# A change to a kernel

A Trainium2 kernel in Tile. Each change is traced through the code before it is run; then its result is given, and at the end why.

## The inputs

From the reference program:

~~~python
D_MODEL = 1024
BATCH = 1
SEQ = 1024
DEPTH = 1
GRID_W = 64
CTX_LEN = 256
D_SSD = D_MODEL
SSD_HEADDIM = 64
SSD_HEADS = D_SSD // SSD_HEADDIM
SSD_GROUPS = 4
SSD_HEADS_PER_GROUP = SSD_HEADS // SSD_GROUPS
SSD_STATE = 128
CONV_W = 5
CHUNK = 128
CONV_DIM = D_SSD + 2 * SSD_GROUPS * SSD_STATE
D_FOURIER = D_MODEL // 2
FOURIER_GROUPS = 4
FOURIER_CH = D_FOURIER // FOURIER_GROUPS
D_MIX = D_SSD + D_FOURIER
D_PROJ = D_SSD + CONV_DIM + 2 * SSD_HEADS + D_FOURIER
N_EXPERT_GROUPS = 4
EXPERTS_PER_GROUP = 8
N_EXPERTS = N_EXPERT_GROUPS * EXPERTS_PER_GROUP
TOP_K_INNER = 2
D_EXPERT = D_MODEL // 2
EXPERT_BLOCK = 128
EPS = 1e-6
kernel_name = 'hybrid_ssd_fourier_hmoe_dit_block'
_drawn_inputs = setup_inputs
def setup_inputs(seed: int = 0) -> dict:
    key = jax.random.key(seed)
    ks = jax.random.split(key, 26)
    f32 = jnp.float32
    def nrm(k, shape, scale):
        return jax.random.normal(k, shape, f32) * scale
    def gain(k, shape):
        return 1.0 + 0.05 * jax.random.normal(k, shape, f32)
    dt0 = jnp.exp(jax.random.uniform(ks[10], (DEPTH, 2, SSD_HEADS), f32,
                                     math.log(1e-3), math.log(1e-1)))
    dt_bias = dt0 + jnp.log(-jnp.expm1(-dt0))
    a_log = jnp.log(jax.random.uniform(ks[11], (DEPTH, 2, SSD_HEADS), f32, 1.0, 16.0))
    return {
        'x': nrm(ks[0], (BATCH, SEQ, D_MODEL), 1.0),
        'c': nrm(ks[1], (BATCH, D_MODEL), 1.0),
        'ctx': nrm(ks[2], (BATCH, CTX_LEN, D_MODEL), 1.0),
        'c_ctx': nrm(ks[3], (D_MODEL,), 1.0),
        'w_mod': nrm(ks[4], (DEPTH, D_MODEL, 6 * D_MODEL), D_MODEL ** -0.5),
        'b_mod': nrm(ks[5], (DEPTH, 6 * D_MODEL), 0.02),
        'norm1': gain(ks[6], (DEPTH, D_MODEL)),
        'w_in': nrm(ks[7], (DEPTH, D_MODEL, D_PROJ), D_MODEL ** -0.5),
        'conv_w': nrm(ks[8], (DEPTH, CONV_W, CONV_DIM), CONV_W ** -0.5),
        'conv_b': nrm(ks[9], (DEPTH, CONV_DIM), 0.02),
        'dt_bias': dt_bias,
        'a_log': a_log,
        'd_skip': gain(ks[12], (DEPTH, SSD_HEADS)),
        'ssd_norm': gain(ks[13], (DEPTH, D_SSD)),
        'w_four': nrm(ks[14], (DEPTH, FOURIER_GROUPS, FOURIER_CH, FOURIER_CH), FOURIER_CH ** -0.5),
        'w_out': nrm(ks[15], (DEPTH, D_MIX, D_MODEL), D_MIX ** -0.5),
        'norm2': gain(ks[16], (DEPTH, D_MODEL)),
        'w_rg': nrm(ks[17], (DEPTH, D_MODEL, N_EXPERT_GROUPS), D_MODEL ** -0.5),
        'b_rg': nrm(ks[18], (DEPTH, N_EXPERT_GROUPS), 0.01),
        'w_re': nrm(ks[19], (DEPTH, N_EXPERT_GROUPS, D_MODEL, EXPERTS_PER_GROUP), D_MODEL ** -0.5),
        'b_re': nrm(ks[20], (DEPTH, N_EXPERT_GROUPS, EXPERTS_PER_GROUP), 0.01),
        'w_eg': nrm(ks[21], (DEPTH, N_EXPERTS, D_MODEL, D_EXPERT), D_MODEL ** -0.5),
        'w_eu': nrm(ks[22], (DEPTH, N_EXPERTS, D_MODEL, D_EXPERT), D_MODEL ** -0.5),
        'w_ed': nrm(ks[23], (DEPTH, N_EXPERTS, D_EXPERT, D_MODEL), D_EXPERT ** -0.5),
        'final_norm': gain(ks[24], (D_MODEL,)),
    }
def setup_inputs(seed=0):
    import zlib
    import numpy as np
    out = dict(_drawn_inputs(seed))
    spreads = {}
    factors = {'d_skip': 5.047, 'b_rg': 3.161, 'b_re': 3.959}
    for name, (base, spread) in spreads.items():
        noise = np.random.default_rng([zlib.crc32(name.encode()), seed]).standard_normal(out[name].shape)
        drawn = base * np.exp(spread * noise) if base else spread * noise
        out[name] = jnp.asarray(drawn.astype(out[name].dtype))
    for name, factor in factors.items():
        out[name] = (out[name] * factor).astype(out[name].dtype)
    return out
~~~

## The kernel

This version passes the check below. Parts that the changes do not touch are left out, as marked.

~~~python
import itertools
from contextlib import ExitStack
import concourse.bass as bass
import concourse.tile as tile
from concourse import mybir
from concourse._compat import with_exitstack
F32 = mybir.dt.float32
F32R = mybir.dt.float32r
I32 = mybir.dt.int32
AF = mybir.ActivationFunctionType
ALU = mybir.AluOpType
AX = mybir.AxisListType
PSUM = bass.MemoryType.PSUM
DRAM = bass.MemoryType.DRAM
P = 128
D = 1024
KT = D // P
L = 1024
LC = 256
NQ = (L + LC) // P
NLAT = L // P
EPS = 1e-6
COL_XS, COL_B, COL_C, COL_DT, COL_F = 1024, 2048, 2560, 3072, 3104
NE = 32
K0 = 2
NFIX = 3
BIG = (3, 4, 5, 0, 6, 7, 1, 8, 2)
FEW = (2,) * 9
LAST = (9, 10, 11)
ROWS = [128] * 8 + [96] * 4 + [64] * 12 + [32] * 6 + [128] * K0
TWO = (64, 32)
NX = 20
NRAW = 12
NPRE = (10, 12)
AHEAD = 2
NSPL = 4
XBUFS = {"xe": 5, "ae": 5}
TINY = 1.0e-37
@with_exitstack
def block_kernel(ctx: ExitStack, tc: tile.TileContext, A):
    nc = tc.nc
    V, S, G, T = nc.vector, nc.scalar, nc.gpsimd, nc.tensor
    const = ctx.enter_context(tc.tile_pool(name="const", bufs=1))
    ps = ctx.enter_context(tc.tile_pool(name="ps", bufs=8, space=PSUM))
    dram = ctx.enter_context(tc.tile_pool(name="dram", bufs=1, space=DRAM))
    def bank(shape=(P, 512)):
        t = ps.tile([P, 512], F32, name="bank", tag="bank")
        return t[: shape[0], : shape[1]]
    def row_ap(ap, n, parts=P):
        return bass.AP(tensor=ap.tensor, offset=ap.offset, ap=[[0, parts], [1, n]])
# ... lines 51 to 54 left out
    rows = begin.enter_context(tc.tile_pool(name="rows", bufs=1, side="right"))
# ... lines 56 to 59 left out
    ident = identr.bitcast(F32)
# ... lines 61 to 68 left out
    for nm, n in (("norm1", 8), ("ssd_norm", 8), ("conv_b", 16), ("conv_w", 80), ("b_mod", 16)):
        src = A[nm]
# ... lines 71 to 73 left out
    cols = const.tile([P, 144], F32, name="cols")
# ... lines 75 to 95 left out
    ones = const.tile([P, P], F32, name="ones")
# ... lines 97 to 132 left out
    yb = dram.tile([2 * L, D], F32, name="yb")
    def load_w():
        if nload[0] == len(order):
            return
        col, n = order[nload[0]]
# ... lines 138 to 156 left out
    def proj(out, w, n, hhi, hlo, t0, t1, step=KT):
# ... lines 158 to 184 left out
    def weave(*parts):
        parts = [[iter(g), w, 0.0] for g, w in parts]
# ... lines 187 to 198 left out
    def mod_slices(slices):
# ... lines 200 to 209 left out
        def finish(s, acc):
            pt = bank((P, 4))
            for i in range(4):
                T.matmul(pt[:, i:i + 1], acc[:, i * P:(i + 1) * P], ones[:, 0:1], start=True, stop=True)
            cs = slice(4 * s, 4 * s + 4)
            V.tensor_add(mcols[:, cs], pt, bcols[:, cs])
            if s in (4, 5):
                V.scalar_tensor_tensor(mcols[:, cs], mcols[:, cs], 1.0, bcols[:, 4 * s + 16:4 * s + 20],
                                       op0=ALU.add, op1=ALU.mult)
# ... lines 219 to 277 left out
        pt = bank((P, len(qs) * P))
# ... lines 279 to 283 left out
        S.activation(dhi, pt, AF.Identity, bias=bmod[:, j, k:k + 1], scale=amod[:, j, k:k + 1])
# ... lines 285 to 331 left out
    for _ in mod_cols(1):
# ... lines 333 to 339 left out
        pt = bank()
# ... lines 341 to 352 left out
    def latent_h():
        for hf in range(2):
# ... lines 355 to 358 left out
            for k in range(KT):
                if hf == 0 and k == 4:
                    norm_in(6, NQ)
                ts = slice(hf * 512, (hf + 1) * 512)
# ... lines 363 to 367 left out
        pt = bank((P, LC))
# ... lines 369 to 391 left out
    def dt_path(dp):
# ... lines 393 to 403 left out
        W = NQ * 32
        pt = bank((P, W))
# ... lines 406 to 411 left out
        ex = dp.tile([P, W], F32, name="dt_e")
        S.activation(ex, v, AF.Abs)
        S.activation(ex, ex, AF.Exp, scale=-1.0)
# ... lines 415 to 427 left out
        V.scalar_tensor_tensor(acc, acc, 2.0, sr, op0=ALU.add, op1=ALU.mult)
# ... lines 429 to 434 left out
        cs, tot = bank((P, W)), bank((P, W))
# ... lines 436 to 466 left out
    def context_states(cw):
        prev = None
        def finish(g, pss):
            h0 = cw.tile([P, 2, 256], F32, name="h0c")
            for d in range(2):
                V.tensor_mul(hv(h0[:, d, :]), hv(pss[0][:, d * 256:(d + 1) * 256]),
                             hb(dec[:, d, 1 if d == 0 else 0, 4 * g:4 * g + 4]))
                V.tensor_add(h0[:, d, :], h0[:, d, :], pss[1][:, d * 256:(d + 1) * 256])
            nc.sync.dma_start(H0_d[:, g], h0)
# ... lines 476 to 492 left out
    def proj_group(g, st):
        st["xs"] = [ga.tile([P, L], F32, name=f"xsT{m}", bufs=2) for m in range(2)]
        st["C"] = ga.tile([P, L], F32, name="CT", bufs=2)
        todo = []
        for col, key in zip(group_cols(g), ("x0", "x1", "B", "C")):
# ... lines 498 to 600 left out
    def ssd_group(g, st):
# ... lines 602 to 620 left out
        def step(dst, src, d, c):
            pt = bank((P, 256))
            T.matmul(pt, tok[:, c, 256:384], xds.pop((d, c)), start=True, stop=True)
            V.tensor_mul(hv(dst), hv(src), hb(dec[:, d, c + 2, h4]))
            V.tensor_add(dst, dst, pt)
            return 0.43
# ... lines 627 to 659 left out
        def off(c):
            po = bank()
# ... lines 662 to 676 left out
        def gate(j, m):
            pt = bank()
            for i in range(4):
                T.transpose(pt[:, i * P:(i + 1) * P], tok[:, j * 4 + i, m * P:(m + 1) * P], ident)
            ts = slice(j * 512, (j + 1) * 512)
            yt = wk.tile([P, 512], F32, name="yt")
            V.scalar_tensor_tensor(yt, st["xs"][m][:, ts], dsk[:, 2 * g + m:2 * g + m + 1], pt, op0=ALU.mult,
                                   op1=ALU.add)
            V.tensor_mul(yt, yt, st["z"][m][:, ts])
            nc.sync.dma_start(gy_d[2 * g + m, :, ts], yt)
            return 0.43
        last = NLAT - 1
# ... lines 689 to 692 left out
        for i in range(last):
# ... lines 694 to 696 left out
            yield step(Hs[:, c - 1, :], hbwd(c), 1, c)
# ... lines 698 to 705 left out
        for c in range(NLAT):
            yield off(c)
            if c < last:
                if c + 1 < last:
                    scale_x(0, c + 1)
                yield step(Hs[:, c, :], hf[-1], 0, c)
                hf.append(Hs[:, c, :])
# ... lines 713 to 730 left out
    sts = [dict() for _ in range(4)]
# ... lines 732 to 735 left out
    ga = ga_ctx.enter_context(tc.tile_pool(name="ga", bufs=1, side="right"))
    dtc = ctx.enter_context(ExitStack())
    dp = dtc.enter_context(tc.tile_pool(name="dtp", bufs=1))
# ... lines 739 to 744 left out
    for g in range(4):
        nxt, w = [proj_z(g, sts[g])], 2
        if g < 3:
            nxt.append(proj_group(g + 1, sts[g + 1]))
# ... lines 749 to 756 left out
    late = ctx.enter_context(tc.tile_pool(name="late", bufs=1))
    g2row = late.tile([P, D], F32, name="g2row")
    NTAB = NE + NFIX + NX
    gate_t = late.tile([P, NTAB], F32, name="gate_t")
    tabs = late.tile([P, 2 * NE], F32, name="tabs")
    idx_t = late.tile([P, NTAB], I32, name="idx_t")
    idx_x = late.tile([P, NTAB], I32, name="idx_x")
    perm = late.tile([1, NE], I32, name="perm")
    first = late.tile([1, K0], I32, name="first")
    noe = late.tile([1, NX + 1], I32, name="noe")
    iot = late.tile([P, NE], F32, name="iot")
    nc.scalar.dma_start(iot, A["k_iota"])
    iotp = late.tile([P, P], F32, name="iotp")
    nc.scalar.dma_start(iotp, A["k_iotp"])
    sid = late.tile([P, 2, 2 * NLAT], F32, name="sid")
    nc.scalar.dma_start(sid, A["k_tok"])
    oh = late.tile([P, NLAT, 2, NE], F32, name="oh")
    posj = late.tile([P, NLAT, 2], F32, name="posj")
    gates = late.tile([P, NLAT, 2], F32, name="gates")
    base = late.tile([P, NLAT + 1, NE], F32, name="base")
    moe_ctx = ctx.enter_context(ExitStack())
    raw_pool = moe_ctx.enter_context(tc.tile_pool(name="raw", bufs=1))
    places_free = list(range(NRAW))
    def new_raw(shape, dt=F32):
        n = places_free.pop(0)
        return n, raw_pool.tile(shape, dt, name="e_raw", tag=f"e_raw{n}")
# ... lines 783 to 786 left out
    xb = dram.tile([L, D], F32, name="xb")
    hb2 = dram.tile([L, D], F32, name="hb2")
    wo = [new_raw([P, 2, 2, 512], F32R)[1] for _ in range(NRAW)]
    places_free.extend(range(NRAW))
    wo_raw = {}
    def load_wo(j, pool, tag, bufs, eng):
        n, k2 = j // 6, j % 6 * 2
        wo_raw[j] = pool.tile([P, 2, 512], F32, name="wo_raw", tag=tag, bufs=bufs)
        eng.dma_start(wo_raw[j], A["w_out"][0, k2 * P:(k2 + 2) * P, n * 512:(n + 1) * 512]
# ... lines 796 to 807 left out
    def tokens(g):
        edge, pab = specs.pop(g)
        ft = fo.tile([P, L], F32, name="ft", bufs=2)
        pa, pb, pn = bank(), bank(), bank((P, 1))
        for s, pt in enumerate((pa, pb)):
# ... lines 813 to 822 left out
        T.matmul(pn, edge[:, 0, :], ones[0:1, 0:1], start=False, stop=True)
# ... lines 824 to 831 left out
    mh, reds, rss, x1s, x1Ts, sq2s, parts, acc = {}, {}, {}, {}, {}, {}, {}, {}
    def split_mix(src, c, n, pool):
        mlo = pool.tile([P, n, P], F32R, name=f"mlo{n}")
        mx = mlo.bitcast(F32)
        nc.sync.dma_start(mx, src[:, :, c * P:(c + 1) * P].rearrange("k p t -> p k t"))
# ... lines 837 to 847 left out
    def prep_rs(c):
        pr = bank((P, 1))
        T.matmul(pr, reds.pop(c), ones[:, 0:1], start=True, stop=True)
        rss[c] = opl.tile([P, 1], F32, name="rs")
        rsqrt_mean(rss[c], pr, D, 4 * EPS, opl)
# ... lines 853 to 885 left out
    xgp = moe_ctx.enter_context(tc.tile_pool(name="xgp", bufs=1, side="right"))
    xgs = [xgp.tile([P, D], F32, name=f"xg{i}") for i in range(2)]
    op = phase2.enter_context(tc.tile_pool(name="op", bufs=1, side="right"))
    ow = phase2.enter_context(tc.tile_pool(name="ow", bufs=2, side="right"))
    wr = op.tile([P, KT, 36], F32, name="wr")
    nc.sync.dma_start(wr[:, :, 0:4], A["w_rg"][0].rearrange("(k p) g -> p k g", p=P))
    for g in range(4):
        nc.sync.dma_start(wr[:, :, 4 + 8 * g:12 + 8 * g], A["w_re"][0, g].rearrange("(k p) e -> p k e", p=P))
    br = op.tile([P, 36], F32, name="br")
    nc.sync.dma_start(br[:, 0:4], row_ap(A["b_rg"], 4))
    nc.sync.dma_start(br[:, 4:36], row_ap(A["b_re"], 32))
    def prep_four(c):
        split_mix(four_d, c, 4, ow)
        x1s[c] = ow.tile([P, D], F32, name="x1", bufs=3)
# ... lines 900 to 907 left out
    for j, nm in ((0, "g1row"), (2, "a2row"), (1, "s2row")):
        row[j] = op.tile([P, D], F32, name=nm)
        with tc.issue_after(last_load.ins):
            nc.sync.dma_start(row[j], mod_d[j:j + 1, :].to_broadcast([P, D]))
    g1row, s2row, a2row = row[0], row[1], row[2]
    mcol = mcols[:, 8:24]
    wra = op.tile([P, KT, 36], F32, name="wra")
    def router_weights():
        V.tensor_tensor(wra, wr, mcol[:, 8:16, None].to_broadcast([P, KT, 36]), op=ALU.mult)
        pt = bank((P, 36))
        for k in range(KT):
            T.matmul(pt, mcol[:, k:k + 1].to_broadcast([P, P]), wr[:, k, :], start=(k == 0), stop=(k == KT - 1))
        V.tensor_add(br, br, pt)
    strict = op.tile([P, P], F32, name="strict")
    V.tensor_sub(strict, tri[:, 0, :], ident)
    V.memset(base[:, 0, :], 0.0)
    for t in xgs:
        G.memset(t, 0.0)
    def mix_in(c, cs, t):
        V.tensor_mul(t, t, g1row[:, cs])
        V.tensor_add(x1s[c][:, cs], x1s[c][:, cs], t)
    MT = 0.65
    def product(units):
        for c, n, part in units:
            if (c, 8) in mh:
                parts[c] = mh.pop((c, 8)) + mh.pop((c, 4))
                sq2s[c] = ow.tile([P, 2], F32, name="sq2", bufs=3)
            ks = range(8, 12) if part else range(0, 8)
            pt = acc[n, part] = bank()
            if (c, n, part) == (NLAT - 1, 1, 1):
                t = ow.tile([P, 512], F32, name="mixt")
                V.tensor_scalar_mul(t, acc[n, 0], rss[c])
                mix_in(c, slice(n * 512, (n + 1) * 512), t)
            for k in ks:
                w = wo[6 * n + k // 2]
                T.matmul(pt, parts[c][k][0], w[:, 0, k % 2], start=(k == ks[0]), stop=False)
                T.matmul(pt, parts[c][k][0], w[:, 1, k % 2], start=False, stop=False)
                T.matmul(pt, parts[c][k][1], w[:, 0, k % 2], start=False, stop=(k == ks[-1]))
                yield MT
            if part:
                cs = slice(n * 512, (n + 1) * 512)
                t = ow.tile([P, 512], F32, name="mixt")
                if (c, n, part) == (NLAT - 1, 1, 1):
                    for i in range(2):
                        ci = slice(n * 512 + i * 256, n * 512 + (i + 1) * 256)
# ... lines 953 to 955 left out
                else:
                    S.activation(t, acc[n, 0], AF.Copy, scale=rss[c])
                    V.tensor_add(t, t, pt)
                    mix_in(c, cs, t)
                S.activation(t, x1s[c][:, cs], AF.Square, accum_out=sq2s[c][:, n:n + 1])
    def second_norm(c):
        ts = slice(c * P, (c + 1) * P)
        x1, sq2 = x1s[c], sq2s[c]
        nc.sync.dma_start(xb[ts, :], x1)
        V.tensor_add(sq2[:, 0:1], sq2[:, 0:1], sq2[:, 1:2])
        rsqrt_mean(sq2[:, 1:2], sq2[:, 0:1], D, EPS, ow)
    def second_mod(c):
        ts = slice(c * P, (c + 1) * P)
        x1, sq2 = x1s[c], sq2s[c]
        h2 = ow.tile([P, D], F32, name="h2", bufs=1)
        V.scalar_tensor_tensor(h2, x1, sq2[:, 1:2], a2row, op0=ALU.mult, op1=ALU.mult)
        h2p = ow.tile([P, D], F32, name="h2p", bufs=1)
        (V if c < NLAT - 1 else G).tensor_tensor(h2p.rearrange("t (k p) -> t p k", p=P),
                                                 h2.rearrange("t (p k) -> t p k", p=P),
                                                 s2row.rearrange("t (p k) -> t p k", p=P), op=ALU.add)
        nc.sync.dma_start(hb2[ts, :], h2p)
    def turn(c, halves=(0, 1)):
        if 0 in halves:
            x1Ts[c] = ow.tile([P, KT, P], F32, name="x1T")
        for j in halves:
            pt = bank()
            for i in range(4):
                k = j * 4 + i
                T.transpose(pt[:, i * P:(i + 1) * P], x1s[c][:, k * P:(k + 1) * P], ident)
            S.activation(x1Ts[c][:, j * 4:(j + 1) * 4, :].rearrange("p k t -> p (k t)"), pt, AF.Copy)
    lgp, lgs, boths, slotp = {}, {}, {}, {}
    def router(c, halves=(0, 1)):
        if 0 in halves:
            lgp[c] = bank((P, 36))
        pt = lgp[c]
        for j in halves:
            for k in range(4 * j, 4 * j + 4):
                T.matmul(pt, x1Ts[c][:, k, :], wra[:, k, :], start=(k == 0), stop=(k == KT - 1))
# ... lines 994 to 1007 left out
        V.tensor_reduce(m, vals, axis=AX.X, op=ALU.max)
        t = rt(n, name + "_t")
        V.tensor_tensor(t, vals, bc(m, n), op=ALU.is_lt)
        V.scalar_tensor_tensor(t, t, 64.0, io(n), op0=ALU.mult, op1=ALU.add)
        ix = rt(1, name + "_i")
        V.tensor_reduce(ix, t, axis=AX.X, op=ALU.min)
        return m, ix
    def token_rows(cs):
        V.tensor_scalar(idx_x[:, cs], idx_t[:, cs], 4 * L - 1 - L, None, op0=ALU.bitwise_and)
    def route(r):
        c0 = 2 * r
        lg = lgs.pop(r)
# ... lines 1020 to 1025 left out
        V.tensor_reduce(pg, eg, axis=AX.X, op=ALU.add)
        V.reciprocal(pg, pg)
        og = rt(4, "og")
        V.tensor_tensor(og, io(4), bc(ig, 4), op=ALU.is_equal)
# ... lines 1030 to 1038 left out
        V.tensor_tensor(o1, io(8), bc(i1, 8), op=ALU.is_equal)
# ... lines 1040 to 1044 left out
        V.tensor_tensor(o2, io(8), bc(i2, 8), op=ALU.is_equal)
        zs = rt(1, "zs")
        V.tensor_reduce(zs, es, axis=AX.X, op=ALU.add)
        V.reciprocal(zs, zs)
        V.tensor_tensor(es, es, bc(zs, 8), op=ALU.mult)
        pj = rt(2, "pj")
        st8 = rt(8, "st8")
        for j, o in enumerate((o1, o2)):
# ... lines 1053 to 1055 left out
        V.tensor_reduce(ps2, pj, axis=AX.X, op=ALU.add)
        V.reciprocal(ps2, ps2)
        V.tensor_tensor(ps2, ps2, pg, op=ALU.mult)
        V.tensor_tensor(gates[:, c0:c0 + 2, :], pj, bc(ps2, 2), op=ALU.mult)
        eid = rt(2, "eid")
        for j, ix in enumerate((i1, i2)):
            V.scalar_tensor_tensor(eid[:, :, j:j + 1], ig, 8.0, ix, op0=ALU.mult, op1=ALU.add)
        ohr = oh[:, c0:c0 + 2]
        for j in range(2):
            V.tensor_tensor(ohr[:, :, j, :], io(NE), bc(eid[:, :, j:j + 1], NE), op=ALU.is_equal)
# ... lines 1066 to 1068 left out
    def places(r):
        c0 = 2 * r
        ohr = oh[:, c0:c0 + 2]
        bothf = boths.pop(r).rearrange("p c e -> p (c e)")
        pp = bank((P, 4 * NE))
        T.matmul(pp[:, 0:2 * NE], strict, bothf, start=True, stop=True)
        T.matmul(pp[:, 2 * NE:], ones, bothf, start=True, stop=True)
# ... lines 1076 to 1088 left out
        for i in range(2):
            for j in range(2):
                V.tensor_scalar(ohs[:, i, j], iotp, posj[:, c0 + i, j:j + 1], None, op0=ALU.is_equal)
        slotp[r] = ohs, rv
    def tables_of(r):
        ohs, rv = slotp.pop(r)
# ... lines 1095 to 1103 left out
    w_g, w_u, w_d = A["w_eg"][0], A["w_eu"][0], A["w_ed"][0]
    def load_part(e, i):
        w = (w_g, w_u, w_d)[i // 2]
        w = w[e] if isinstance(e, int) else w[bass.ds(e, 1)].rearrange("o k n -> (o k) n")
        place, raw = new_raw([P, 4, 512])
        if i < 4:
            load = nc.sync.dma_start(raw, w.rearrange("(p k) n -> p k n", p=P)[:, i % 2 * 4:i % 2 * 4 + 4, :])
        else:
            load = nc.sync.dma_start(raw.rearrange("p (k j) n -> p k (j n)", j=2),
                                     w[i % 2 * 2 * P:(i % 2 + 1) * 2 * P, :].rearrange("(k p) n -> p k n", p=P))
        loads.append(load.ins)
        if len(loads) > AHEAD:
            tc.add_manual_dep(load.ins, loads[-1 - AHEAD].name,
                              mybir.DependencyInfo(mybir.DependencyClass.Sync, mybir.DependencyReason.DATA),
                              reason="loads in flight")
        return place, raw
    steps = [[NE - K0 + e] for e in range(K0)]
    groups = [list(range(K0))]
    few = iter(range(LAST[-1] + 1, NE - K0))
    for r, m in zip(BIG, FEW):
        groups.append(list(range(len(steps), len(steps) + 1 + m)))
        steps += [[r, NE + r] if r < NFIX else [r]] + [[next(few)] for _ in range(m)]
    groups.append(list(range(len(steps), len(steps) + len(LAST))))
    steps += [[r] for r in LAST]
    assert len(steps) == NE
    def units_of(group):
        if len(group) == 2:
            b, f = group
            return [(b, 0), (f, 0), (b, 1), (f, 1), (b, 2), (f, 2)]
        if group == groups[-1]:
            return [(st, u) for u in range(3) for st in group]
# ... lines 1135 to 1145 stand in the diff
                regs[st] = nc.values_load(perm[0:1, col:col + 1], engines=[mybir.EngineType.SP], min_val=0,
                                          max_val=NE - 1)
            weights[st, i] = load_part(regs.get(st, st), i)
    def done(st, i):
        if weights[st, i][0] is None:
            return
        places_free.append(weights[st, i][0])
        load_ahead()
    CW = 24 * MT
    N1 = NLAT - 2
    first_c = [(0, n, part) for part in range(2) for n in range(2)]
    mid_c = [[(c, n, part) for n in range(2) for part in range(2)] for c in range(1, N1)]
    last_c = [(c, n, part) for n in range(2) for c in (N1, N1 + 1) for part in range(2)]
    def end_tile(c):
        second_norm(c)
        if c < NLAT - 1:
            second_mod(c)
        if c + 2 < NLAT:
            prep_ssd(c + 2)
            prep_four(c + 2)
    tasks = []
    def at(t, f, *args):
        tasks.append((t, f, args))
    at(6.5 * MT, prep_rs, 0)
    at(15.5 * MT, router_weights)
    for c in range(N1):
        t = c * CW
        at(t + 20.5 * MT, prep_rs, c + 1)
        t += CW
        at(t + MT, end_tile, c)
        at(t + 8.0, turn, c)
        at(t + 10.5, router, c)
        if c % 2:
            at(t + 10.6, route, c // 2)
            at(t + CW + 8.0, places, c // 2)
            at(t + CW + 13.0, tables_of, c // 2)
    t = N1 * CW
    at(t + 2.0, prep_rs, N1 + 1)
    at(t + 1.5 * CW + MT, end_tile, N1)
    for c, h, dt in ((N1, 0, 0.5), (N1 + 1, 0, 1.0), (N1, 1, 1.5)):
        at(t + dt * CW + 5.0, turn, c, [h])
        at(t + dt * CW + 7.0, router, c, [h])
# ... lines 1188 to 1190 left out
    for dt in itertools.chain(*(product(u) for u in (first_c, *mid_c, last_c))):
        now += dt
        while tasks and tasks[0][0] <= now + 0.01:
            _, f, args = tasks.pop(0)
            f(*args)
    second_norm(NLAT - 1)
    for _, f, args in tasks:
        f(*args)
    nc.sync.dma_start(g2row, mod_d[3:4, :].to_broadcast([P, D]))
    load_ahead(K0, NPRE[0])
    turn(NLAT - 1, [1])
    router(NLAT - 1, [1])
    route(3)
    second_mod(NLAT - 1)
    load_ahead(K0, NPRE[1])
    places(3)
    tables_of(3)
    V.tensor_scalar(idx_t[:, NE - K0:NE], tabs[:, 0:K0], sid[:, 1, 0:1], None, op0=ALU.add)
    token_rows(slice(NE - K0, NE))
    V.tensor_copy(gate_t[:, NE - K0:NE], tabs[:, NE:NE + K0])
    phase2.close()
    mp = moe_ctx.enter_context(tc.tile_pool(name="moe", bufs=2))
    def tmp(shape, name, dt=F32):
        return mp.tile(shape, dt, name=name, bufs=1)
    def sums(row, name):
        t = tmp([P, 2, NE], name)
        V.tensor_copy(t[:, 0], row)
        for i, d in enumerate((1, 2, 4, 8, 16)):
# ... lines 1219 to 1222 left out
    def rows_of(col):
        return ROWS[col] if col < NE else P
    last_gather = [None]
    taken = itertools.count()
    def rows_at(src, idx, n, xg, last=L - 1):
        i = G.indirect_dma_start(out=xg[:n], out_offset=None, in_=src, bounds_check=last, oob_is_err=False,
                                 in_offset=bass.IndirectOffsetOnAxis(ap=idx[:n], axis=0))
        last_gather[0] = i.ins
        return xg[:n]
    def gather(col):
        return rows_at(hb2, idx_x[:, col:col + 1], rows_of(col), xgs[next(taken) % len(xgs)])
    def rank_experts():
        eye = ident[0:NE, 0:NE]
        key, t = tmp([NE, NE], "rk_k"), tmp([NE, NE], "rk_t")
        V.scalar_tensor_tensor(key, base[0:NE, NLAT, :], float(NE), iot[0:NE], op0=ALU.mult, op1=ALU.subtract)
# ... lines 1238 to 1240 left out
        V.tensor_reduce(kc, t, axis=AX.X, op=ALU.add)
        V.tensor_scalar(t, key, kc, None, op0=ALU.is_gt)
        V.tensor_reduce(rc, t, axis=AX.X, op=ALU.add)
        pm = tmp([NE, NE], "rk_p")
        V.tensor_scalar(pm, iot[0:NE], rc, None, op0=ALU.is_equal)
        pc = tmp([NE, 1], "rk_pc")
        V.tensor_scalar_add(pc, sid[0:NE, 1, 0:1], -2.0 * L)
        pt = bank((NE, 2 * P))
        for i in range(2):
            T.transpose(pt[:, i * P:(i + 1) * P], tabs[:, i * NE:(i + 1) * NE], ident)
# ... lines 1251 to 1258 left out
        V.tensor_scalar(idx_t[:, 0:n], pp[:, 0:n], sid[:, 1, 0:1], None, op0=ALU.add)
        token_rows(slice(0, n))
# ... lines 1261 to 1263 left out
        for v, g in itertools.groupby([2 * P] * NFIX + ROWS[NFIX:]):
# ... lines 1265 to 1269 left out
        V.tensor_reduce(cc, cap, axis=AX.X, op=ALU.add)
        return rc, cc
    def more_tables(rc, cc):
        t = tmp
        NO = NFIX + NX
        pr = bank((P, 2 * NE))
        for i, c in enumerate((rc, cc)):
            T.matmul(pr[:, i * NE:(i + 1) * NE], c.to_broadcast([NE, P]), ident[0:NE, 0:NE], start=True, stop=True)
# ... lines 1278 to 1281 left out
        V.tensor_sub(ov, base[:, NLAT, :], rk[:, 1])
        V.tensor_scalar_add(ovi, ov, 127.0)
        V.tensor_scalar(ovi, ovi, 7, None, op0=ALU.arith_shift_right)
# ... lines 1285 to 1289 left out
        cmp, oc, pj = t([NX, NE], "cmp"), t([NX, 1], "oc"), t([NX, 1], "opj")
        V.tensor_scalar_add(pj, sid[0:NX, 1, 0:1], -2.0 * L)
        V.tensor_scalar(cmp, ob[0:NX], pj, None, op0=ALU.is_le)
        V.scalar_tensor_tensor(cmp, inc[0:NX], pj, cmp, op0=ALU.is_gt, op1=ALU.mult)
        V.tensor_mul(cmp, cmp, iot[0:NX])
        V.tensor_reduce(oc, cmp, axis=AX.X, op=ALU.add)
        yield
        po = bank((1, NX))
        T.matmul(po, oc, ident[0:NX, 0:NX], start=True, stop=True)
        oef = t([1, NX + 1], "oef")
        V.tensor_copy(oef[:, 0:NX], po)
        V.tensor_copy(oef[:, NX:], inc[0:1, NE - 1:NE])
        V.tensor_copy(noe, oef)
        yield
        N2 = NLAT * 2
# ... lines 1305 to 1307 left out
        for i, row in enumerate((rk[:, 0], rk[:, 1], ob)):
# ... lines 1309 to 1311 left out
            xs3.append(x)
# ... lines 1313 to 1317 left out
        V.tensor_scalar(bi, bi, 7, None, op0=ALU.arith_shift_right)
        V.tensor_copy(bf, bi)
        slot = t([P, N2], "ovsl")
        V.scalar_tensor_tensor(slot, bf, -128.0, xc, op0=ALU.mult, op1=ALU.add)
        xq, g2 = t([P, N2], "ovxq"), t([P, N2], "ovg2")
        V.scalar_tensor_tensor(xq, xo, NFIX + 1.0, bf, op0=ALU.add, op1=ALU.add)
        V.scalar_tensor_tensor(xq, bf, 0.0, xq, op0=ALU.is_ge, op1=ALU.mult)
        V.tensor_scalar(g2, xr, float(NFIX), None, op0=ALU.is_lt)
        V.scalar_tensor_tensor(g2, bf, -1.0, g2, op0=ALU.is_equal, op1=ALU.mult)
        V.scalar_tensor_tensor(g2, xr, 1.0, g2, op0=ALU.add, op1=ALU.mult)
# ... lines 1328 to 1333 left out
        for m in range(0, N2, 4):
            px = bank((P, 2 * NO))
            for n in range(m, m + 4):
                ohx = mp.tile([P, NO], F32, name="ohx")
                V.tensor_scalar(ohx, iot[:, 0:NO], xq[:, n:n + 1], None, op0=ALU.is_equal)
                ohs = mp.tile([P, P], F32, name="ohs")
                V.tensor_scalar(ohs, iotp, slot[:, n:n + 1], None, op0=ALU.is_equal)
                rv = mp.tile([P, 2, NO], F32, name="rv")
# ... lines 1342 to 1349 left out
        V.tensor_scalar(idx_t[:, NE:], acc[:, 0:NO], sid[:, 1, 0:1], None, op0=ALU.add)
        token_rows(slice(NE, NTAB))
        V.tensor_copy(gate_t[:, NE:], acc[:, NO:])
    def split(raw, k):
        hi = mp.tile([P, 2, 512], F32R, name="e_hi", bufs=NSPL)
        lo = mp.tile([P, 2, 512], F32R, name="e_lo", bufs=NSPL)
        w = raw[:, k:k + 2, :]
        S.activation(hi, w, AF.Copy)
        V.tensor_tensor(lo, w, hi.bitcast(F32), op=ALU.subtract)
        return hi, lo
    def kind_of(cols):
        return "three" if len(cols) > 1 else "two" if rows_of(cols[0]) in TWO else "one"
    def turned(src, kind, name, kt, whole=None):
        n = src.shape[0]
        def new(part, m, dt):
            t = mp.tile([P, kt, P], dt, name=name + part, tag=name, bufs=XBUFS[name])
            return t.rearrange("p k t -> p (k t)")[:, 0:kt * m].rearrange("p (k t) -> p k t", t=m)
        if kind == "one":
            whole = new("w", n, F32) if whole is None else whole
        elif kind == "two":
            whole = new("b", 2 * n, F32R)
            hi, lo = whole[:, :, 0:n], whole[:, :, n:2 * n]
        else:
            hi, lo = new("h", n, F32R), new("l", n, F32R)
        for j in range(0, kt, 4):
            pt = bank((P, 4 * n))
            for i in range(4):
                T.transpose(pt[:, i * n:(i + 1) * n], src[:, (j + i) * P:(j + i + 1) * P], ident[:n, :n])
            pt = pt.rearrange("p (k t) -> p k t", t=n)
            if kind == "one":
                S.activation(whole[:, j:j + 4, :], pt, AF.Copy)
            else:
                S.activation(hi[:, j:j + 4, :], pt, AF.Copy)
                V.tensor_sub(lo[:, j:j + 4, :], pt, hi[:, j:j + 4, :].bitcast(F32))
        return (whole,) if kind == "one" else (hi, lo, whole)
    def mm(out, kind, x, k, w, i, first, last):
        if kind == "one":
# ... lines 1387 to 1400 left out
    def rows_bank(kind, x):
        return bank(((x[2] if kind == "two" else x[0]).shape[2], 512))
    def folded(pt, t):
        n = t.shape[0]
        if pt.shape[0] == n:
            return pt
        S.activation(t, pt[n:2 * n], AF.Copy)
        V.tensor_add(t, t, pt[0:n])
        return t
    def half_up(kind, xs, st, i0, mid):
        pts = [rows_bank(kind, x) for x in xs]
        for k2 in range(0, KT, 2):
            part = i0 + k2 // 4
            raw = weights[st, part][1]
            w = raw[:, k2 % 4:k2 % 4 + 2, :] if kind == "one" else split(raw, k2 % 4)
            for x, pt in zip(xs, pts):
                for i in range(2):
                    mm(pt, kind, x, k2 + i, w, i, k2 + i == 0, k2 + i == KT - 1)
            if k2 % 4:
                done(st, part)
            if k2 == 4:
# ... lines 1422 to 1429 stand in the diff
        for k in range(4):
            raw = weights[st, 4 + k // 2][1]
            w = raw[:, k % 2 * 2:k % 2 * 2 + 2, :] if kind == "one" else split(raw, k % 2 * 2)
            for n in range(2):
                for a, pt in zip(as_, pts[n]):
                    mm(pt, kind, a, k, w, n, k == 0, k == 3)
            if k % 2:
                done(st, 4 + k // 2)
            if k == 1:
                mid()
        for n in range(2):
            ns = slice(n * 512, (n + 1) * 512)
            for col, y, pt in zip(cols, ys, pts[n]):
                m = rows_of(col)
                V.scalar_tensor_tensor(y[:, ns], folded(pt, y[:, ns]), gate_t[:m, col:col + 1], g2row[:m, ns],
                                       op0=ALU.mult, op1=ALU.mult)
        return list(zip(cols, ys))
    def put_rows(dst, idx, col, y, last):
        return G.indirect_dma_start(
            out=dst, out_offset=bass.IndirectOffsetOnAxis(ap=idx[:rows_of(col), col:col + 1], axis=0), in_=y,
            in_offset=None, bounds_check=last, oob_is_err=False)
    def keep_rows(col, y):
        put_rows(yb, idx_t, col, y, 2 * L - 1)
    def up_gate(pg, n):
        t = mp.tile([P, 512], F32, name="e_t", bufs=5)[:n]
        S.activation(t, folded(pg, t), AF.Silu)
        return t
    def up_prod(t, pu):
        n = t.shape[0]
        a = mp.tile([P, 512], F32, name="e_a", tag="e_t", bufs=5)[:n]
        V.tensor_mul(a, t, folded(pu, a))
        return a
    class Expert:
        def __init__(self, st, cols):
            self.st, self.cols, self.kind = st, cols, kind_of(cols)
        def fetch(self):
            self.rows = [gather(c) for c in self.cols]
        def turn_x(self):
            self.xs = [turned(x, self.kind, "xe", KT) for x in self.rows]
        def turn_a(self):
            self.ats = [turned(a, self.kind, "ae", 4) for a in self.as_]
        def unit(self, u, mid):
            if u == 0:
                pg = half_up(self.kind, self.xs, self.st, 0, mid)
                self.ts = [up_gate(p, rows_of(c)) for p, c in zip(pg, self.cols)]
            elif u == 1:
                pu = half_up(self.kind, self.xs, self.st, 2, mid)
# ... lines 1477 to 1483 stand in the diff
    for st in groups[0]:
        experts[st].fetch()
    xgs.append(mp.tile([P, D], F32, name="xg", bufs=1))
    V.memset(xgs[-1], 0.0)
    for e in range(K0):
        with tc.issue_after(last_gather[0]):
            G.memset(first[:, e:e + 1], e)
        regs[e] = nc.values_load(first[:, e:e + 1], engines=[mybir.EngineType.SP], min_val=0, max_val=NE - 1)
    load_ahead(K0)
    tables = more_tables(*rank_experts())
    load_ahead()
    for st in groups[0]:
        experts[st].turn_x()
    def run_group(n, group, then, beside):
        late = []
        held = 0
        for st in then:
            held += len(steps[st])
            if held <= len(xgs):
                experts[st].fetch()
            else:
                late.append(experts[st].fetch)
        units = units_of(group)
        at_mid = {}
        for st in group:
            u = units.index((st, 1)) + 1
            at_mid.setdefault(u, []).append(experts[st].turn_a)
        for i, st in enumerate(then):
            at_mid.setdefault(max(len(units) - len(group) + i - 1, 0), []).extend([experts[st].turn_x, *late])
            late = []
        for i, (st, u) in enumerate(units):
            def mid():
                for f in [*at_mid.get(i, []), *beside.get((i, 0), [])]:
                    f()
            experts[st].unit(u, mid)
            for f in beside.get((i, 1), []):
                f()
            if n or i > 2:
                next(tables, None)
    for n, group in enumerate(groups[:-1]):
        then = groups[n + 1]
        if any(len(steps[st]) > 1 for st in then):
            for _ in tables:
# ... lines 1527 to 1574 stand in the diff
        sq2 = mp.tile([P, 3], F32, name="fsq", bufs=3)[:n]
        S.activation(o, x, AF.Square, accum_out=sq2[:, 0:1])
        yield
# ... lines 1578 to 1647 stand in the diff
    t = {}
    t["k_ident"] = np.eye(P, dtype=np.float32)
    le = (i[:, None] <= i[None, :])
    t["k_tri"] = np.stack([le, le.T], 1).astype(np.float32)
    t["k_sel4"] = np.tile(np.eye(2, dtype=np.float32), (2, 1))
    t["k_mask"] = (np.stack([~le, ~le.T], 1) * np.float32(-1e30)).astype(np.float32)
    n = np.arange(P)
    ang = 2 * np.pi * (n[:, None] * n[None, :] % P) / P
    t["k_dft"] = (np.stack([np.cos(ang), np.sin(ang)], 1) / np.sqrt(L * P)).astype(np.float32)
    n = np.arange(256)
    tab = np.zeros((4, 2, P, 256))
    for q, (f, odd) in enumerate(((np.cos, 0), (np.cos, 1), (np.sin, 0), (np.sin, 1))):
        tab[q] = f((2 * np.pi / L) * (n[:, None] * (2 * n[None, :] + odd) % L)).reshape(2, P, 256)
    t["k_tab"] = np.ascontiguousarray(tab.transpose(2, 0, 1, 3)).astype(np.float32)
    t["k_alt"] = np.where(n % 2 == 0, 1.0, -1.0).astype(np.float32)[None]
    t["k_iota"] = np.tile(np.arange(NE, dtype=np.float32), (P, 1))
    t["k_iotp"] = np.tile(np.arange(P, dtype=np.float32), (P, 1))
    p = np.arange(P, dtype=np.float32)[:, None]
    tok = np.zeros((P, 2, 2 * NLAT), np.float32)
    tok[:, 0] = np.arange(2 * NLAT) // 2 * P + p + np.arange(2 * NLAT) % 2 * L - 2 * L
    tok[:, 1] = 2 * L + p
    t["k_tok"] = tok
    t["k_zero"] = np.zeros((1, D), np.float32)
    return t
_INS = ["x", "c", "ctx", "c_ctx", "w_mod", "b_mod", "norm1", "w_in", "conv_w", "conv_b", "dt_bias", "a_log",
        "d_skip", "ssd_norm", "w_four", "w_out", "norm2", "w_rg", "b_rg", "w_re", "b_re", "w_eg", "w_eu", "w_ed",
        "final_norm"]
def kernel(**inputs):
    import numpy as np
    import concourse.bacc as bacc
    from concourse.bass_utils import run_bass_kernel_spmd
    nc = bacc.Bacc("TRN2", target_bir_lowering=False, num_devices=1)
    arrays = {n: np.ascontiguousarray(inputs[n]) for n in _INS}
    arrays.update(_tables())
    A = {}
    feed = {}
    for n, a in arrays.items():
        feed[f"in_{n}"] = a
        A[n] = nc.dram_tensor(f"in_{n}", a.shape, mybir.dt.from_np(a.dtype), kind="ExternalInput").ap()
    A["out"] = nc.dram_tensor("out_0", (1, L, D), F32, kind="ExternalOutput").ap()
    with tile.TileContext(nc) as tc:
        block_kernel(tc, A)
    r = run_bass_kernel_spmd(nc, [feed], core_ids=[0])
    return r.results[0]["out_0"]
~~~

## The check

Each version is built for the chip and then run in the instruction-level simulator with its race detector on. The run must end, and the outputs must be finite and agree with the reference within bounds. A version can fail by a data race, a semaphore race, a deadlock, NaN or inf, wrong values, a read of memory that it has not written, or a refusal by the build. The simulator fills memory that was never written with NaN and refuses most reads of bytes that still belong to an earlier tile. Tile gives a tile its slot at its first write; tiles of one tag take their slots in the order in which the code first writes them, while other ready work may be reordered; a deadlock over slots is found when the kernel is built. The race detector takes semaphore waits and drains, with what follows from them, as order. Queue order serves between TensorE's matmuls and transposes, except in the row-tile case below; on another engine it does not order a compute instruction's write after an earlier compute instruction's read, whatever the distance. It also counts as data races, when nothing orders them, two engines on one PSUM bank and 32-partition quadrant, reads included; two matmuls from different row tiles of one tiling mode into one bank and quadrant; and two Pool instructions in which different Q7 cores both read or both write the same 16 partitions, the cores being counted from each operand's start partition. A wait on an engine's compute instruction covers its earlier compute instructions. Most reads of SBUF or PSUM bytes last written under another tensor's name are refused, padding included.

## Change 1, to the kernel above

~~~diff
--- before.py
+++ after.py
@@ -1135,11 +1135,19 @@
         b, f, f2 = group
         return [(b, 0), (f, 0), (f, 1), (b, 1), (f2, 0), (f2, 1), (b, 2), (f, 2), (f2, 2)]
     seq = [(st, 2 * u + i) for g in groups for st, u in units_of(g) for i in range(2)]
+    end = seq[-6:]
+    seq[-6:] = [("fin", 0), ("fin", 1), ("fin", 2), ("fin", 3), end[0], ("fin", 4), end[1], ("fin", 5), end[2],
+                ("fin", 6), end[3], ("fin", 7), end[4], end[5]]
     weights, regs = {}, {}
     def load_ahead(upto=NE, n=None):
         for j in range(len(weights), n or len(seq)):
             st, i = seq[j]
-            if st >= upto or not places_free:
+            if not places_free:
+                break
+            if st == "fin":
+                weights[st, i] = fin_load(i)
+                continue
+            if st >= upto:
                 break
             if st >= K0 and st not in regs:
                 col = steps[st][0]
@@ -1422,8 +1430,9 @@
                 mid()
         return pts
     def down(kind, cols, as_, st, mid):
-        if st == NE - 1:
-            ys = [mp.tile([P, D], F32, name="e_yl", tag="e_lo", bufs=NSPL)[:rows_of(col)] for col in cols]
+        if st >= NE - 1:
+            ys = [(more_y if st >= NE else mp.tile([P, D], F32, name="e_yl", tag="e_lo", bufs=NSPL))[:rows_of(col)]
+                  for col in cols]
         else:
             ys = [mp.tile([P, D], F32, name="e_y", bufs=2)[:rows_of(col)] for col in cols]
         pts = [[rows_bank(kind, a) for a in as_] for _ in range(2)]
@@ -1477,7 +1486,7 @@
                 self.as_ = [up_prod(t, p) for t, p in zip(self.ts, pu)]
             else:
                 self.ys = down(self.kind, self.cols, self.ats, self.st, mid)
-                if self.st != NE - 1:
+                if self.st not in groups[-1]:
                     for col, y in self.ys:
                         keep_rows(col, y)
     experts = [Expert(st, cols) for st, cols in enumerate(steps)]
@@ -1527,48 +1536,21 @@
                 pass
         run_group(n, group, then, {})
     n_more = nc.values_load(noe[0:1, NX:NX + 1], min_val=0, max_val=NX)
-    class Halves:
-        def __init__(self, e, i):
-            w = (w_g, w_u, w_d)[i // 2][bass.ds(e, 1)].rearrange("o k n -> (o k) n")
-            self.parts = []
-            for j in range(2):
-                t = mp.tile([P, 2, 512], F32, name="e_half", tag="e_hi", bufs=NSPL)
-                if i < 4:
-                    k = i % 2 * 4 + 2 * j
-                    nc.sync.dma_start(t, w.rearrange("(p k) n -> p k n", p=P)[:, k:k + 2, :])
-                else:
-                    k = i % 2 * 2 + j
-                    nc.sync.dma_start(t.rearrange("p k n -> p (k n)"), w[k * P:(k + 1) * P, :])
-                self.parts.append(t)
-        def __getitem__(self, at):
-            return self.parts[at[1].start // 2][:, 0:2, :]
-    def more(j):
-        with tc.If(n_more > j):
-            e = nc.values_load(noe[0:1, j:j + 1], min_val=0, max_val=NE - 1)
-            more_expert = Expert(NE + j, [NE + NFIX + j])
-            more_expert.fetch()
-            more_expert.xs = [turned(more_expert.rows[0], "one", "xe", KT, more_x)]
-            for u in range(3):
-                weights.update({(NE + j, i): (None, Halves(e, i)) for i in (2 * u, 2 * u + 1)})
-                if u == 2:
-                    more_expert.ats = [turned(more_expert.as_[0], "one", "ae", 4, more_a)]
-                more_expert.unit(u, lambda: None)
-                for i in (2 * u, 2 * u + 1):
-                    weights.pop((NE + j, i))
-            if j + 1 < NX:
-                more(j + 1)
-    more_x = mp.tile([P, KT, P], F32, name="more_x", tag="xe", bufs=XBUFS["xe"])
-    more_a = mp.tile([P, 4, P], F32, name="more_a", tag="ae", bufs=XBUFS["ae"])
-    more(0)
     out = A["out"][0]
-    fin_rows, stores = {}, []
-    fn = mp.tile([P, D], F32, name="fn", tag="e_lo", bufs=NSPL)
-    def fin_load(c):
-        ts = slice(c * P, (c + 1) * P)
-        fin_rows[c] = [mp.tile([P, D], F32, name=f"fin{i}", tag=t, bufs=b)
-                       for i, (t, b) in enumerate((("xe", XBUFS["xe"]), ("e_hi", NSPL), ("e_lo", NSPL)))]
-        for t, src in zip(fin_rows[c], (xb, yb[0:L], yb[L:2 * L])):
-            nc.sync.dma_start(t, src[ts])
+    stores = []
+    fn = mp.tile([P, D], F32, name="fn", tag="xe", bufs=XBUFS["xe"])
+    nc.sync.dma_start(fn, row_ap(A["final_norm"], D))
+    def fin_load(c, tag=None):
+        place, ys = new_raw([P, 2, D])
+        x = mp.tile([P, D], F32, name="fin_x", tag=tag or ("e_hi", "e_lo")[c % 2], bufs=NSPL)
+        nc.sync.dma_start(x, xb[c * P:(c + 1) * P])
+        nc.sync.dma_start(ys, yb.rearrange("(j t) d -> t j d", j=2)[c * P:(c + 1) * P])
+        return place, ys, x
+    def after_stores(p):
+        for st in stores:
+            tc.add_manual_dep(p.ins, st.ins.name,
+                              mybir.DependencyInfo(mybir.DependencyClass.Sync, mybir.DependencyReason.DATA),
+                              reason="rows written before")
     def norm_steps(x, o, n, put, *more_rows):
         for y in more_rows:
             V.tensor_add(x, x, y)
@@ -1578,70 +1560,127 @@
         V.tensor_scalar(sq2[:, 1:2], sq2[:, 0:1], 1.0 / D, EPS, op0=ALU.mult, op1=ALU.add)
         G.tensor_tensor(sq2[:, 2:3], sq2[:, 1:2], neg_half[:n, 0:1], op=ALU.pow)
         yield
-        V.scalar_tensor_tensor(o, x, sq2[:, 2:3], fn[:n], op0=ALU.mult, op1=ALU.mult)
-        put(o)
+        V.scalar_tensor_tensor(x, x, sq2[:, 2:3], fn[:n], op0=ALU.mult, op1=ALU.mult)
+        put(x)
         yield
+    def token_tile(c, ordered=False):
+        place, ys, x = weights["fin", c]
+        def put(x):
+            p = nc.scalar.dma_start(out[c * P:(c + 1) * P, :], x)
+            if ordered:
+                after_stores(p)
+            stores.append(p)
+        yield from norm_steps(x, ys[:, 0], P, put, ys[:, 0], ys[:, 1])
     running = {}
-    def tick(i):
-        if i < NLAT:
-            x, y, y2 = fin_rows.pop(i)
-            def put(o):
-                stores.append(nc.scalar.dma_start(out[i * P:(i + 1) * P, :], o))
-            running[i] = norm_steps(x, y, P, put, y, y2)
-            next(running[i])
-            if i + 2 < NLAT:
-                fin_load(i + 2)
-        for c in (i - 1, i - 2):
-            if c in running:
-                next(running[c])
+    def step(*cs):
+        for c in cs:
+            if c not in running:
+                running[c] = token_tile(c) if c < NLAT else last_rows(c - NLAT)
+            next(running[c])
+            if c < NLAT and weights["fin", c][0] is not None:
+                places_free.append(weights["fin", c][0])
+                weights["fin", c] = (None, *weights["fin", c][1:])
+                load_ahead()
     e_last = [experts[st] for st in groups[-1]]
     idx_o = late.tile([P, len(LAST)], I32, name="idx_o")
+    idx_f = late.tile([P, 2, len(LAST)], F32, name="idx_f")
+    same = mp.tile([P, len(LAST), P], F32, name="same", tag="xe", bufs=XBUFS["xe"])
+    xgs_of = [(0, 1), (2, 1), (0, 1)]
     sums_of = {}
+    def pairs():
+        for i, e in enumerate(e_last):
+            col = e.cols[0]
+            V.tensor_scalar(idx_o[:, i:i + 1], idx_t[:, col:col + 1], L, None, op0=ALU.bitwise_xor)
+            V.tensor_copy(idx_f[:, 0, i:i + 1], idx_t[:, col:col + 1])
+            V.tensor_copy(idx_f[:, 1, i:i + 1], idx_o[:, i:i + 1])
+        for j in (1, 2):
+            dg = mp.tile([P, P], F32, name="dg", tag="e_t", bufs=5)
+            V.tensor_scalar_mul(dg, ident, idx_f[:, 1, j:j + 1])
+            po = bank((P, P))
+            T.matmul(po, ones, dg, start=True, stop=True)
+            for i in range(j):
+                V.tensor_scalar(same[:, i + j - 1], po, idx_f[:, 0, i:i + 1], None, op0=ALU.is_equal)
     def others(i):
         col = e_last[i].cols[0]
         n = rows_of(col)
-        V.tensor_scalar(idx_o[:, i:i + 1], idx_t[:, col:col + 1], L, None, op0=ALU.bitwise_xor)
-        sums_of[i] = [rows_at(xb, idx_x[:, col:col + 1], n, xgs[i % 2 * 2]),
-                      rows_at(yb, idx_o[:, i:i + 1], n, xgs[1], 2 * L - 1)]
+        k, k2 = xgs_of[i]
+        sums_of[i] = [rows_at(xb, idx_x[:, col:col + 1], n, xgs[k]),
+                      rows_at(yb, idx_o[:, i:i + 1], n, xgs[k2], 2 * L - 1)]
     def sum_others(i):
         x, y = sums_of[i]
         V.tensor_add(x, x, y)
-    def finish(i):
+    def shared(j):
+        n = rows_of(e_last[j].cols[0])
+        pts = []
+        for h in range(2):
+            pt = bank((n, 512))
+            for i in range(j):
+                col, y = e_last[i].ys[0]
+                m = rows_of(col)
+                T.matmul(pt, same[:m, i + j - 1, :n], y[:, h * 512:(h + 1) * 512], start=i == 0, stop=i == j - 1)
+            pts.append(pt)
+        return pts
+    def add_shared(j, pts):
+        x = e_last[j].ys[0][1] if j == 2 else sums_of[j][0]
+        for h, pt in enumerate(pts):
+            hs = slice(h * 512, (h + 1) * 512)
+            V.tensor_add(x[:, hs], x[:, hs], pt)
+    def last_rows(i):
         col, y = e_last[i].ys[0]
         n = rows_of(col)
         def put(o):
             p = put_rows(out, idx_x, col, o, L - 1)
-            for st in stores:
-                tc.add_manual_dep(p.ins, st.ins.name,
-                                  mybir.DependencyInfo(mybir.DependencyClass.Sync, mybir.DependencyReason.DATA),
-                                  reason="rows written before")
+            after_stores(p)
             stores[:] = [p]
         o = mp.tile([P, D], F32, name="fin_o", tag="e_hi", bufs=NSPL)[:n]
-        running[NLAT + i] = norm_steps(sums_of[i][0], o, n, put, y)
-        next(running[NLAT + i])
-    def first_loads():
-        nc.sync.dma_start(fn, row_ap(A["final_norm"], D))
-        fin_load(0)
-        fin_load(1)
+        yield from norm_steps(sums_of[i][0], o, n, put, y)
     def go(f, *args):
         return lambda: f(*args)
-    def on(i):
-        return lambda: next(running[NLAT + i])
-    beside = {(1, 1): [first_loads], (2, 1): [go(tick, 0)], (3, 0): [go(tick, 1)], (3, 1): [go(tick, 2)],
-              (4, 0): [go(tick, 3)], (4, 1): [go(tick, 4), go(others, 0)], (5, 0): [go(tick, 5)],
-              (5, 1): [go(sum_others, 0)], (6, 0): [go(tick, 6)], (6, 1): [go(tick, 7)],
-              (7, 0): [go(tick, 8), go(others, 1)], (7, 1): [go(tick, 9), go(finish, 0)],
-              (8, 0): [go(sum_others, 1), on(0), go(finish, 1)]}
+    kept = {}
+    def share(j):
+        kept[j] = shared(j)
+    beside = {(0, 1): [pairs], (1, 0): [go(step, 0)], (1, 1): [go(step, 0, 1)], (2, 0): [go(step, 0, 1, 2)],
+              (2, 1): [go(step, 1, 2, 3), go(others, 0)], (3, 0): [go(step, 2, 3)], (3, 1): [go(step, 3, 4)],
+              (4, 0): [go(sum_others, 0), go(others, 1), go(step, 4, 5)], (4, 1): [go(step, 4, 5)],
+              (5, 0): [go(step, 5, 6)], (5, 1): [go(step, 6, 7), go(sum_others, 1)], (6, 0): [go(step, 6, 7)],
+              (6, 1): [go(step, 7, NLAT)], (7, 0): [go(share, 1), go(step, NLAT)],
+              (7, 1): [lambda: add_shared(1, kept[1]), go(step, NLAT, NLAT + 1), go(others, 2)],
+              (8, 0): [go(step, NLAT + 1)]}
     with tc.manual_schedule():
         run_group(len(groups), groups[-1], [], beside)
-        on(0)()
-        on(1)()
-        others(2)
-        on(1)()
+        add_shared(2, shared(2))
+        step(NLAT + 1)
+    more_x = mp.tile([P, KT, P], F32, name="more_x", tag="xe", bufs=XBUFS["xe"])
+    more_a = mp.tile([P, 4, P], F32, name="more_a", tag="ae", bufs=XBUFS["ae"])
+    more_y = mp.tile([P, D], F32, name="more_y", tag="e_lo", bufs=NSPL)
+    def more(j):
+        with tc.If(n_more > j):
+            e = nc.values_load(noe[0:1, j:j + 1], min_val=0, max_val=NE - 1)
+            weights.update({(NE + j, i): load_part(e, i) for i in range(6)})
+            more_expert = Expert(NE + j, [NE + NFIX + j])
+            more_expert.fetch()
+            more_expert.xs = [turned(more_expert.rows[0], "one", "xe", KT, more_x)]
+            for u in range(3):
+                if u == 2:
+                    more_expert.ats = [turned(more_expert.as_[0], "one", "ae", 4, more_a)]
+                more_expert.unit(u, lambda: None)
+            if j + 1 < NX:
+                more(j + 1)
+            if j == 0:
+                others(2)
+                for ex in e_last[:2]:
+                    keep_rows(*ex.ys[0])
+                for c in range(NLAT):
+                    weights["fin", c] = fin_load(c, "e_hi")
+                    for _ in token_tile(c, True):
+                        pass
+                    places_free.append(weights["fin", c][0])
+    more(0)
+    with tc.manual_schedule():
         sum_others(2)
-        finish(2)
-        on(2)()
-        on(2)()
+        step(NLAT + 2)
+        step(NLAT + 2)
+        step(NLAT + 2)
 def _tables():
     import numpy as np
     i = np.arange(P)
~~~

### Trace

1. The hunks in order.
   - Hunk 1: `seq[-6:]` becomes 14 entries, 8 of them `("fin", c)`. `load_ahead` sends these to `fin_load`, using the `e_raw{n}` places.
   - Hunk 2: `down` gives steps of NE and above `more_y`, tag `e_lo`.
   - Hunk 3: steps 29, 30 and 31 no longer scatter to `yb`.
   - Hunk 4: `Halves` and the early `more(0)` go. `fn` moves to tag `xe`. `fin_load` takes one raw place plus `fin_x` (`e_hi`/`e_lo`).
   - Hunk 5: `norm_steps` works in place. `token_tile`, `step`, `pairs` (`idx_f`, `same` on `xe`, `dg` on `e_t`, one bank each), `shared`, `add_shared` and a new `beside` arrive. `more` runs after the last group, then step 31 is finished.

2. Can a token load be issued before the `yb` scatters it must see? Steps are 2 + 9·3 + 3 = 32, so the old `seq` has 192 entries and the new one 200. Entries 174 to 185 are units 0 and 1 of steps 29 to 31, exactly NRAW = 12. After group 9, 174 places have been returned and entries 0 to 185 are loaded. Entry 186, `("fin", 0)`, is issued at the first `done(29, 0)`, after every `keep_rows` of steps 0 to 28 was traced. `yb` is a DRAM tile, so Tile orders the read after them. `fin_load` is bound by then. Closed.

3. Is each token tile loaded before its first `step`? `done` fires at k2 = 2, before `mid` at k2 = 4.
   - Unit 0 loads fin0 and fin1; unit 1's mid has fin2, and `step(0)` returns a place, giving fin3.
   - Unit 1's end loads end[0], and `step(1)` gives fin4.
   - Unit 2 gives end[1], then fin5 from `step(2)`, end[2], then fin6 from `step(3)`.
   - Unit 3 gives end[3], then fin7, then end[4] from `step(4)`; unit 4 gives end[5].
   First steps are c = 0 at (1,0), 1 at (1,1), 2 at (2,0), 3 at (2,1), 4 at (3,1), 5 at (4,0), 6 at (5,0), 7 at (5,1). Each follows its load. Down parts for step 29, needed in unit 6, are there by unit 2.

4. Is a raw place given back too early? The first `next` traces both adds and `S.activation(ys[:, 0], x, ...)`, the last access to `ys`. The place returns after that, and the next tile of that tag waits for the release. `[P, 2, D]` is 8192 bytes, as is `[P, 4, 512]`.

5. Each c from 0 to 7 occurs three times in `beside`; tile 7 is at (5,1), (6,0), (6,1). All eight stores are therefore in `stores` before the put of `last_rows(0)` at (7,1). That put waits on them, the next put waits on it, and `stores[:] = [p]` keeps the chain. Overlapping `out` rows are ordered.

6. Slots under the manual schedule.
   - `e_hi`: fin 0, 2, 4, 6, then `fin_o`. Steps 29 to 31 have 96 rows, hence kind "one" with no split. Tile 0 is stored at (2,0), long before `fin_o` at (6,1).
   - `e_lo`: fin 1, 3, 5, 7, then `e_yl` in unit 8, after tile 1's store at (2,1).
   - `xe`, five slots: three last-group inputs, `fn`, `same`. Group 9's inputs are dead before unit 0 of the last group. `more_x` comes after the inputs are consumed.
   - `e_t`, five: t29, dg, dg, t30, t31, then the products; a dg is released by its matmul, t29 by its product.
   - `e_y`, two: y29 and y30 stay live. Step 31 and the extra experts take no `e_y`.
   - `fsq`, three: at (2,0) tile 0 finishes before tile 2 begins.
   No instruction needs a slot released only by a later one.

7. PSUM: unit 7 holds two `down` banks and two from `share(1)`, read by `add_shared` at (7,1). That is four of eight. Each `shared` accumulation starts with `start=i == 0` in its own bank, so the zero region that the Trainium skill's PSUM page describes is not shared with an open group.

8. Does `same` select the right rows? `po` = ones.T @ dg, so po[p, q] is step j's index at q with bit L flipped. The comparison is with step i's index at p. Slots i + j − 1 are 0, 1, 2, no clash. The matmul puts y_i[p] into row q. The integers are small. Padding cannot match if it sits at 2048 + p: the flipped form is 3072 + q. Operands are `[:96]` on both sides, `dg` is fp32 SBUF, and every partition of `same` and `idx_f` is written.

9. Are contributions counted once? Step 29's rows omit partners in 30 and 31, but those tokens are written again later. Step 30 adds y29 to `sums_of[1][0]`; step 31 adds y29 and y30 to its own y. The partner `yb` rows were not scattered, so the gather must find zeros. The initial fill of `yb` is in left-out lines. The old version also read the last expert's unwritten rows in `fin_load`, and `k_zero` exists, which makes a fill likely.

10. The xgs buffers: (0,1), (2,1), (0,1). `others(1)` at (4,0) follows `sum_others(0)`. `others(2)` at (7,1) follows the third step of `last_rows(0)`, whose put reads xgs[0]. xgs[1] was consumed at (5,1). Step 30 sits in xgs[2]. Tile waits on the put before overwriting. Out-of-range rows keep older finite data.

11. The branch. All 12 places are back, so six `load_part` calls fit, and `done` returns them. `load_ahead` has an empty range, since len(weights) is at least 206 against 200. The extra fetches may overwrite xgs[0] and xgs[1], but `if j == 0` calls `others(2)` again. That gather is traced before `keep_rows` of steps 29 and 30, so y29 and y30, already inside step 31's y, are not added twice. Then all tokens are recomputed with both kept, each store waiting on `stores`, and step 31's rows are written last. y29 and y30 were only read meanwhile. Correct whether or not overflow occurs.

12. Do waits cross the `If` badly? Loads inside name loads outside, and the final put names stores inside. Ordinary tile dependencies cross it too: `sum_others(2)` reads what the branch may gather. Tile schedules the block as a unit. Nothing printed shows that a manual edge is treated otherwise, but this remains a risk. The old form had no manual edge into a branch.

13. Space: `idx_f` holds 24 bytes per partition, padded to 32. Everything else reuses tags at existing sizes. `out` rows go from `x`, which the in-place multiply writes before `put(x)`. The square's junk output goes to `ys[:, 0]` or `fin_o`.

14. No failure was found. The riskiest new access is the token load of `yb` through `load_ahead`. It is closed by the count 174 + 12 = 186, which puts it after the last `keep_rows`. Next is the regather in the branch, closed by `others(2)` standing before `keep_rows(*ex.ys[0])`. The residue is the manual edges across the `If` and the unseen fill of `yb`. The forecast is a pass.

Verdict before the run: it passes the check (chance of passing: 77 in 100).

### Result

The version passed the check. It also gave the right result on a Trainium2 chip.

## Why change 1 passed

A near version deadlocked:

~~~text
DeadlockException: Deadlock detected!
Tile more_y_12342 (needed by I-12343, BassTileConditionalBlock from kernel.py::1657) is waiting for a slot of tag 'e_lo' of pool 'moe' (bufs=4); only 1 of that tag's slots is held (by e_yl_12312), but this control-flow block can't start until as many are free as its body uses.
If the tiles on a line above must be live at the same time, raise bufs= for their tag or give some of them another tag.
  line 1727, in kernel: with tile.TileContext(nc) as tc:
~~~

From that version to this one:

~~~diff
--- before.py
+++ after.py
@@ -1541,7 +1541,7 @@
     fn = mp.tile([P, D], F32, name="fn", tag="xe", bufs=XBUFS["xe"])
     nc.sync.dma_start(fn, row_ap(A["final_norm"], D))
-    def fin_load(c):
+    def fin_load(c, tag=None):
         place, ys = new_raw([P, 2, D])
-        x = mp.tile([P, D], F32, name="fin_x", tag=("e_hi", "e_lo")[c % 2], bufs=NSPL)
+        x = mp.tile([P, D], F32, name="fin_x", tag=tag or ("e_hi", "e_lo")[c % 2], bufs=NSPL)
         nc.sync.dma_start(x, xb[c * P:(c + 1) * P])
         nc.sync.dma_start(ys, yb.rearrange("(j t) d -> t j d", j=2)[c * P:(c + 1) * P])
@@ -1672,5 +1672,5 @@
                     keep_rows(*ex.ys[0])
                 for c in range(NLAT):
-                    weights["fin", c] = fin_load(c)
+                    weights["fin", c] = fin_load(c, "e_hi")
                     for _ in token_tile(c, True):
                         pass
~~~

The most fragile place is the branch `more(0)`. It now runs while `e_yl`, step 31's output on tag `e_lo`, stays live for `step(NLAT + 2)` after the block. With bufs=4, that leaves three `e_lo` slots free.

The near version's body took `e_lo` for `more_y` and, through `("e_hi", "e_lo")[c % 2]`, for the four odd token tiles. The message names `more_y` waiting, one slot held by `e_yl`, and a block that cannot start until as many slots are free as its body uses. It prints no count; four, the whole tag, is likely. `e_yl` is released only after the block, so the wait never ends.

Here `fin_load(c, "e_hi")` puts all eight branch tiles on `e_hi`, where nothing is live across the block: both earlier `fin_o` tiles are done, and the third is created afterwards. `e_lo` is then needed only by `more_y`, with three free.

Before the change, `more(0)` ran ahead of the last group, used `e_hi` for `e_half`, and no `e_yl` existed yet.

The trace in hindsight. The forecast was right. One detail is false and harmless: step 1 says that step 31 no longer scatters to `yb`, but the old `if self.st != NE - 1:` already kept it from doing so; only steps 29 and 30 changed. Steps 2, 3 and 11 carried it: entry 186 follows the last `keep_rows`, every token load precedes its first `step`, and the branch regathers before keeping steps 29 and 30. Step 6 counted slots only "under the manual schedule", so the branch's demand on `e_lo` beside the live `e_yl`, where the near version broke, was never tested; step 12 asked only about edges and waits. Step 9 rested on a left-out fill of `yb`, step 12 on a guess about manual edges across the `If`. The build, simulator and chip passes settle both for the path those inputs took; whether an overflowing input was run is not shown.

To carry over. When a `tc.If` block is moved to where a tile is live across it, count for each tag the slots that the tiles first written in the whole body use against those left free at the block's start, because the block can't start until as many are free as its body uses.
